# A change to a kernel

A Trainium2 kernel in raw Bass. Each change is traced through the code before it is run; then its result is given, and at the end why.

## The inputs

From the reference program:

~~~python
D_MODEL = 1024
BATCH = 1
SEQ = 1024
DEPTH = 1
DEC_BATCH = 8
DEC_SEQ = 1
PAST_LEN = 8192
PAGE_SIZE = 128
MLA_HEADS = 8
MLA_NOPE = 64
MLA_ROPE = 32
MLA_VDIM = 64
Q_LORA = 384
KV_LORA = 256
HG_HEADS = 4
HG_DK = 128
HG_DV = 128
HG_CHUNK = 32
MLA_WIDTH = MLA_HEADS * MLA_VDIM
HG_QK = HG_HEADS * HG_DK
HG_WIDTH = HG_HEADS * HG_DV
MIX_WIDTH = MLA_WIDTH + HG_WIDTH
OFF_CKV = Q_LORA
OFF_KR = OFF_CKV + KV_LORA
OFF_HG = OFF_KR + MLA_ROPE
IN_COLS = OFF_HG + 2 * HG_QK + 2 * HG_WIDTH
MEM_TOKENS = 256
MEM_HEADS = 4
MEM_HDIM = 128
D_FF = 2816
CONV_W = 3
Q_BLOCK = 128
ROPE_BASE = 10000.0
EPS = 1e-6
kernel_name = 'hybrid_mla_hgrn2_decode_step'
~~~

The reference program's inputs, by name, type and shape:

~~~text
x_prompt: float32 [1, 1024, 1024]
x_sample: float32 [8, 1, 1024]
mem_prompt: float32 [1, 256, 1024]
cache_ckv: float32 [1, 640, 128, 256]
cache_krope: float32 [1, 640, 128, 32]
page_table: int32 [8, 64]
cache_mem_k: float32 [1, 8, 256, 4, 128]
cache_mem_v: float32 [1, 8, 256, 4, 128]
state_hgrn: float32 [1, 8, 4, 128, 128]
state_conv: float32 [1, 8, 2, 2816]
norm_mix: float32 [1, 1024]
w_in: float32 [1, 1024, 2720]
norm_q: float32 [1, 384]
norm_kv: float32 [1, 256]
w_uq: float32 [1, 384, 8, 96]
w_uk: float32 [1, 256, 8, 64]
w_uv: float32 [1, 256, 8, 64]
hg_lb_raw: float32 [2, 512]
norm_hg: float32 [1, 128]
w_out: float32 [1, 1024, 1024]
norm_memx: float32 [1, 1024]
norm_mem: float32 [1, 1024]
w_mq: float32 [1, 1024, 4, 128]
w_mk: float32 [1, 1024, 4, 128]
w_mv: float32 [1, 1024, 4, 128]
w_mo: float32 [1, 4, 128, 1024]
norm_ffn: float32 [1, 1024]
w_up: float32 [1, 1024, 5632]
conv_w: float32 [1, 3, 2816]
conv_b: float32 [1, 2816]
w_down: float32 [1, 2816, 1024]
norm_final: float32 [1024]
~~~

## The kernel

This version passes the check below. Parts that the changes do not touch are left out, as marked.

~~~python
from contextlib import ExitStack
import numpy as np
import concourse.bass as bass
from concourse import mybir
ALU = mybir.AluOpType
ACT = mybir.ActivationFunctionType
AX = mybir.AxisListType.X
F32 = mybir.dt.float32
F32R = mybir.dt.float32r
I32 = mybir.dt.int32
U32 = mybir.dt.uint32
P = 128
D = 1024
KD = D // P
T = 1024
NT = T // P
NS = 8
TT = T + NS
NCH = 3
CH = TT // NCH
PAGE = 128
NPG = 64
H = 8
NOPE, ROPE, VD = 64, 32, 64
QK = NOPE + ROPE
QL, KVL = 384, 256
KQ, KV = QL // P, KVL // P
HG = 4
# ... lines 29 to 34 left out
MT = 256
# ... lines 36 to 43 left out
SCALE = float(QK) ** -0.5
MSCALE = float(P) ** -0.5
NEG = -1e30
GP = 16
NG = NPG // GP
# ... lines 49 to 52 left out
def build_program(nc, i, o):
    ctx = ExitStack()
    with ctx:
        top = [(nc.sbuf_base + 31) // 32 * 32]
        def at(name, shape, dt, off):
            return nc.alloc_sbuf_tensor_at(name, shape, dt, offset=off)
# ... lines 59 to 64 left out
        def place(start, end, *items):
            out = []
            for name, shape, dt in items:
                out.append(at(name, shape, dt, start))
                start += (size(shape) + 31) // 32 * 32
            assert start <= end, (items[-1][0], start - end)
            return out
        ident = keep("ident", [P, P])
        causal = keep("causal", [P, P])
        hmask = keep("hmask", [P, P], U32)
        ones = keep("ones", [P, P])
# ... lines 76 to 79 left out
        gains = keep("gains", [P, 56])
# ... lines 81 to 91 left out
        S0 = top[0]
        RB1 = keep("RB1", [P, TT])
        RB2 = keep("RB2", [P, TT])
        SQ = keep("SQ", [P, TT])
        SS = keep("SS", [P, TT])
        S1 = top[0]
        A0 = top[0]
        XH = keep("XH", [P, KD, TT], F32R)
        XL = keep("XL", [P, KD, TT], F32R)
        A1 = B0 = top[0]
        B1 = 229344
        PS = ctx.enter_context(nc.psum_tensor("PS", [P, 8, 512], F32))
        xstage = place(B0, B1, *[(f"xstage{n}", [P, D], F32) for n in range(4)])
        crow, cvrow, scrow = place(B0 + 4 * 4096, B1, ("crow", [54, P], F32), ("cvrow", [88, P], F32), ("scrow", [16, FF], F32))
        HGO, t1, v0, vtok = place(B0, B1, ("HGO", [P, HG, TT], F32), ("t1", [P, TT], F32), ("v0", [P, TT], F32), ("vtok", [P, NT, P], F32))
        t0, tqa, t2, ketok, U, Sst, AT, RM = place(
            B0 + (HG + 3) * TT * 4, B1, *[(n, [P, TT], F32) for n in ("t0", "tqa", "t2")], ("ketok", [P, NT, P], F32),
            ("U", [P, 4, 4, P], F32), ("Sst", [P, 17, P], F32), ("AT", [P, 2, 4, P], F32), ("RM", [P, P], F32))
        lbt, dec, smp = place(atail_at, atail_at + NF * 40, ("lbt", [P, 24], F32), ("dec", [P, 32], F32), ("smp", [P, 64], F32))
# ... lines 111 to 138 stand in the diff
        Ps = place(S0, S0 + 4128, *[(f"Ps{n}", [P, 512], F32) for n in range(2)])
        PTs = place(S0 + 2 * 4128, S0 + 3 * 4128, *[(f"PTs{n}", [P, 4, P], F32) for n in range(2)])
        dsm = at("dsm", [P, TT], F32, S0 + 4128)
# ... lines 142 to 171 left out
        def sem(name):
            return ctx.enter_context(nc.semaphore(name))
        psum_full = {"d": sem("dense_full"), "r": sem("rec_full")}
        freed = {n: sem(f"freed_{n}") for n in ("v", "s", "rv", "rs")}
# ... lines 176 to 179 left out
        hi_done, lo_done, sq_done, ss_done = sem("hi_done"), sem("lo_done"), sem("sq_done"), sem("ss_done")
        rstd_new, rstd_raw = sem("rstd_new"), sem("rstd_raw")
# ... lines 182 to 186 left out
        f_exp, f_den, f_rec, f_sig, f_new, f_log = [sem(n) for n in ("f_exp", "f_den", "f_rec", "f_sig", "f_new", "f_log")]
        b_new, b_exp, b_nexp, chain_new = [sem(n) for n in ("b_new", "b_exp", "b_nexp", "chain_new")]
        gate_new, g_exp, g_den, g_rec, qk_new = [sem(n) for n in ("gate_new", "g_exp", "g_den", "g_rec", "qk_new")]
        o_sq, o_ms, o_rstd = sem("o_sq"), sem("o_ms"), sem("o_rstd")
        os_ms, os_rstd, os_new = sem("os_ms"), sem("os_rstd"), sem("os_new")
        ones_set = sem("ones_set")
        wuk_in, qs_new, qz_new = sem("wuk_in"), sem("qs_new"), sem("qz_new")
        page_in = [sem(f"page_in{n}") for n in range(4)]
        part_zero, kr_turned, kp_turned, kp_used = [sem(n) for n in ("part_zero", "kr_turned", "kp_turned", "kp_used")]
        g_max, seq_w, seq_wd, seq_l, seq_o = sem("g_max"), sem("seq_w"), sem("seq_wd"), sem("seq_l"), sem("seq_o")
        c_new, c_exp, c_diff, c_fac, ls_new, lat_new = [sem(n) for n in ("c_new", "c_exp", "c_diff", "c_fac", "ls_new", "lat_new")]
        cat_hi, cat_lo = sem("cat_hi"), sem("cat_lo")
        mem_in, mk_out, mv_out = sem("mem_in"), sem("mk_out"), sem("mv_out")
        m_max, m_new, om_hi = sem("m_max"), sem("m_new"), sem("om_hi")
        sk_in, sv_in = [sem(f"sk_in{n}") for n in range(2)], sem("sv_in")
        qs_set, prod_done, s_max, s_exp, s_new2 = sem("qs_set"), sem("prod_done"), sem("s_max"), sem("s_exp"), sem("s_new2")
        ab_new, conv_new, conv_exp, act_new, act_hi, act_lo = [sem(n) for n in ("ab_new", "conv_new", "conv_exp", "act_new", "act_hi", "act_lo")]
        tail_out = sem("tail_out")
        y_out = [sem(f"y_out{n}") for n in range(4)]
# ... lines 206 to 212 stand in the diff
            before = [last_of[b] for b in banks if b in last_of]
            stream = "r" if by[0] == "r" else "d"
            nth[stream] += 1
            nth[by] += 1
            uses[key] = (nth[stream], banks, by, nth[by], before, stream)
            for b in banks:
                last_of[b] = (by, nth[by])
        dense_set = [0]
        def use_dense(key, by="v"):
            dense_set[0] ^= 1
            use(key, [3 * dense_set[0] + n for n in range(3)], by)
        def use_sums(key):
            use(key, [3 * (dense_set[0] ^ 1) + n for n in range(3)], "s")
        def use_stat(key):
            use(key, [6, 7], "s")
            use((key, "samples"), [6], "s")
        def full(eng, key):
            eng.wait_ge(psum_full[uses[key][5]], uses[key][0])
        def emptied(eng, key):
            eng.wait_ge(freed[uses[key][2]], uses[key][3])
        def bank(key, n=0):
            return PS[:, uses[key][1][n], :]
        def chunks(key, lo=0, hi=P, n=CH):
            b = uses[key][1]
            return PS[lo:hi, b[0]:b[0] + NCH, 0:n]
        def by3(ap):
            return ap.rearrange("p (c n) -> p c n", c=NCH)
        jobs, job_no = [], {}
        def job(name, k, pieces):
            job_no[name] = len(jobs)
            jobs.append((name, k, pieces))
        def cols(w, a, b):
            return w[:, a:b].rearrange("(k p) m -> p k m", p=P)
        w_in, w_uq = i["w_in"][0], i["w_uq"][0].rearrange("c h d -> c (h d)")
        w_uk, w_uv = i["w_uk"][0].rearrange("l h n -> l (h n)"), i["w_uv"][0].rearrange("l h n -> l (h n)")
        for h in range(HG):
# ... lines 249 to 263 stand in the diff
        w_mq, w_mk, w_mv = (i[n][0].rearrange("d h e -> d (h e)") for n in ("w_mq", "w_mk", "w_mv"))
        w_up, w_down = i["w_up"][0], i["w_down"][0]
        for c in range(KD):
            job(("out", c), KD, [(0, cols(w_out, c * P, c * P + P))])
# ... lines 268 to 292 left out
        hi_before, ss_before, a_, b_ = {}, {}, 0, 0
# ... lines 294 to 324 left out
        for h in range(HG):
            for name in ("f", "g", "q", "i"):
                use_dense((name, h))
# ... lines 328 to 353 stand in the diff
            use(("S", u), [2 * (h % 2)] if q < 4 else [2 * (h % 2), 2 * (h % 2) + 1], "s")
        plan_s(units[0]), plan_s(units[1])
        for n, u in enumerate(units):
# ... lines 357 to 456 left out
        def _(sp):
# ... lines 458 to 464 left out
            for name, n in (("norm_mix", 8), ("norm_memx", 8), ("norm_mem", 8), ("norm_ffn", 8), ("norm_final", 8),
                            ("norm_q", 3), ("norm_kv", 2), ("norm_hg", 1), ("hg_lb_raw", 8)):
                src = i[name] if name == "norm_final" else i[name].rearrange("a c -> (a c)")
                sp.dma_start(crow[row:row + n, :], src.rearrange("(k p) -> k p", p=P)).then_inc(consts_in, 16)
# ... lines 469 to 472 left out
            sp.dma_start(OTMP[0:GT, 0, 0:GP].bitcast(I32), i["page_table"].rearrange("b (g j) -> (b g) j", j=GP)).then_inc(consts_in, 16)
# ... lines 474 to 477 left out
            for j in range(2, len(jobs)):
                load_weight(sp, j)
                if j % 4 == 2 and 4 < j <= 4 * HG + 2:
                    h = j // 4 - 1
                    if h:
# ... lines 483 to 494 stand in the diff
                    for m in range(2):
                        sp.dma_start(mraw[m][:, :], i["mem_prompt"][0, m * P:m * P + P]).then_inc(mem_in, 16)
                if j == job_no[("mv", 3)]:
                    full(sp, ("mq", MH - 1))
                    for b in range(NS):
                        sp.dma_start(sV[b][:, :, :], i["cache_mem_v"][0, b].rearrange("(t p) h e -> p t (h e)", p=P)).then_inc(sv_in, 16)
# ... lines 501 to 507 stand in the diff
                emptied(sp, ("y", n, 0)), emptied(sp, ("y", n, 1))
# ... lines 509 to 516 left out
        def sequence_values(eng, step, b):
# ... lines 518 to 521 left out
            eng.tensor_tensor(Oacc[:, b, :], Og[:, 0, :], Og[:, 1, :], ALU.add).then_inc(seq_o, 1)
        @block.gpsimd
        def _(gp):
            steps = [0]
            def step(ins):
                steps[0] += 1
                ins.then_inc(pstep, 1)
                gp.wait_ge(pstep, steps[0])
            def split_weight(j):
# ... lines 531 to 534 left out
                hi, lo, raw = (r[j % 2][:, 0:k * P] for r in (whi, wlo, wraw))
# ... lines 536 to 558 left out
        def _(pe):
            def begin(key):
                for by, n in uses[key][4]:
                    pe.wait_ge(freed[by], n)
            def end(ins, stream="d"):
                ins.then_inc(psum_full[stream], 1)
            def dense(name, hi, lo, ready, n=CH, m=P, order=None, tile=lambda t: t, then=lambda t: None):
                j, k = job_no[name], jobs[job_no[name]][1]
                begin(name)
                pe.wait_ge(w_split, j + 1)
                wh, wl = wtile(whi, j), wtile(wlo, j)
                for t in order or range(k):
                    ready(t)
# ... lines 572 to 591 stand in the diff
                end(ins)
            def sample_sums(stage):
                key = ("stat_" + stage, "samples")
                begin(key)
                end(pe.matmul(bank(key)[:, 0:NS], ones[:, :], SS[:, T:TT], start=True, stop=True))
            def turn(key, tiles):
                begin(key)
                at_ = 0
                for tile in tiles:
                    w = tile.shape[0]
                    ins = pe.transpose(bank(key)[0:tile.shape[1], at_:at_ + w], tile, ident[0:w, 0:w])
                    at_ += w
                end(ins, uses[key][5])
# ... lines 605 to 617 left out
            def mix_ready(k):
# ... lines 619 to 678 left out
            def recurrence(h, slot):
# ... lines 680 to 709 left out
                elif slot == 29:
                    hg_sample_turn_out(h)
            for h in range(HG):
                for n, name in enumerate(("f", "g", "q", "i")):
                    dense((name, h), XH, XL, mix_ready, then=lambda t: recurrence(h - 1, 8 * n + t) if h
# ... lines 715 to 731 stand in the diff
                begin(key)
# ... lines 733 to 749 stand in the diff
                begin(key)
                w = (q + 1) * P
                for c0 in range(0, w, 512):
                    c1 = min(w, c0 + 512)
                    ins = pe.matmul(bank(key, c0 // 512)[:, 0:c1 - c0], qT[0:QK, h, q * P:q * P + P], kT[0:QK, h, c0:c1],
# ... lines 755 to 762 left out
            def attention_values(n, u):
# ... lines 764 to 766 left out
                for m in range(q + 1):
                    for hh in range(2):
# ... lines 769 to 771 left out
                        ins = pe.matmul(PS[r:r + 64, uses[key][1][0], 0:P], V[:, m, c:c + VD], PTr[hh][:, m, :],
                                        start=(m == 0), stop=(m == q), skip_group_check=True)
# ... lines 774 to 780 stand in the diff
                turn_probabilities(n, u)
# ... lines 782 to 796 left out
            def part_scores(g):
                begin(("pp", g, 0)), begin(("pp", g, 1))
                b, kr = g // NG, KRT[:, g % 2, :]
# ... lines 800 to 891 left out
            for h in range(MH):
                dense(("mq", h), BH, BL, lambda t: pe.wait_ge(lo_done, hi_before["memx"] + t + 1),
                      then=memory_turns if h == 1 else lambda t: None)
# ... lines 895 to 967 left out
            for kind, what in ffn_order():
                if kind == "up":
                    for name in ("a", "b"):
                        dense((name, what), BH, BL, lambda t: pe.wait_ge(lo_done, hi_before["ffn"] + t + 1),
                              then=lambda t: sample_sums("ffn") if (name, what, t) == ("b", 0, 0) else None)
# ... lines 973 to 987 left out
            for n in range(NT + 1):
                w = P if n < NT else NS
                for half in range(2):
                    key = ("y", n, half)
                    begin(key)
                    for k in range(4):
                        pe.wait_ge(hi_done, hi_before["final"] + 4 * half + k + 1)
# ... lines 995 to 997 left out
        def _(act):
            steps = [0]
            def step(ins):
                steps[0] += 1
                ins.then_inc(sstep, 1)
                act.wait_ge(sstep, steps[0])
            def rstd_rows(key, out, width):
                full(act, key)
                if key == "stat_mem":
                    src, var = bank(key)[:, 0:MT], SS[:, 0:MT]
                else:
                    src, var, = chunks(key), by3(SS[:, :])
                    out = by3(out)
# ... lines 1011 to 1021 stand in the diff
                emptied(act, key)
                step(act.activation(out, SS[:, :], ACT.Ln))
                act.activation(out, out, ACT.Exp, scale=-0.5).then_inc(rstd_raw, 1)
            def rstd(out, src, width, done):
                step(act.activation(out, src, ACT.Ln, bias=eps[0:out.shape[0], 0:1], scale=1.0 / width))
                act.activation(out, out, ACT.Exp, scale=-0.5).then_inc(done, 1)
            def split_and_square(stage, gain, src, hi, ready, n):
                for k in range(n):
                    ready(k)
                    act.activation(hi[:, k, :], src[:, k, :], ACT.Copy, scale=gains[:, gain + k:gain + k + 1]).then_inc(hi_done, 1)
                    if k:
                        if k > 1:
                            act.wait_ge(ss_done, ss_before[stage] + k - 1)
                        act.activation(SQ[:, 0:src.shape[2]], src[:, k, :], ACT.Square).then_inc(sq_done, 1)
                    else:
                        act.activation(SS[:, 0:src.shape[2]], src[:, k, :], ACT.Square).then_inc(sq_done, 1)
# ... lines 1038 to 1078 left out
            for h in range(HG + 1):
# ... lines 1080 to 1100 left out
                if here:
                    act.wait_ge(f_new, h + 1)
                    act.activation(t2[:, 0:T], t0[:, 0:T], ACT.Ln).then_inc(f_log, 1)
                    act.wait_ge(g_raw, h + 1)
                    act.activation(v0[:, :], HGO[:, h, :], ACT.Exp, scale=-1.0).then_inc(g_exp, 1)
                if h:
                    update_out(r, 1, 2), update_out(r, 1, 3)
                if here:
                    act.wait_ge(b_new, h + 1)
                    act.activation(t2[:, 0:T], t0[:, 0:T], ACT.Exp).then_inc(b_exp, 1)
                    act.activation(t0[:, 0:T], t0[:, 0:T], ACT.Exp, scale=-1.0).then_inc(b_nexp, 1)
# ... lines 1112 to 1115 left out
                if here:
                    if h:
# ... lines 1118 to 1157 stand in the diff
                act.wait_ge(p_max, n + 1)
# ... lines 1159 to 1161 left out
                act.activation(Pr[n % 2][:, 0:w], PS[:, b0:b0 + 2, :].rearrange("p b k -> p (b k)")[:, 0:w], ACT.Exp,
                               bias=small[:, 96 + n % 4:97 + n % 4], accum_out=small[:, 100 + n % 4:101 + n % 4]).then_inc(freed["s"], 1)
            emptied(act, "ckvs")
            exp_scores(0, units[0])
            exp_scores(1, units[1])
# ... lines 1167 to 1172 stand in the diff
                act.activation(PTr[n % 2][:, 0:m, :].rearrange("p m q -> p (m q)"), bank(("pt", u, 0))[:, 0:m * P], ACT.Copy).then_inc(freed["s"], 1)
                if n + 2 < len(units):
                    exp_scores(n + 2, units[n + 2])
# ... lines 1176 to 1184 stand in the diff
                act.activation(out, src, ACT.Copy).then_inc(freed["s"], 1)
            for n in (0, 2):
                copy_out(("wk", n), wukT[0:NOPE, 2 * n:2 * n + 2, :].rearrange("p h l -> p (h l)"), bank(("wk", n))[0:NOPE, :])
# ... lines 1188 to 1190 left out
            def group_exp(g):
# ... lines 1192 to 1194 left out
                act.activation(Ps[g % 2][:, :].rearrange("p (t r c) -> p r t c", t=4, r=4),
                               bank(("ps", g)).rearrange("p (r t c) -> p r t c", t=4, r=4), ACT.Exp, bias=nmax[:, g:g + 1], accum_out=lsum[:, g:g + 1])\
                   .then_inc(freed["s"], 1)
            def sequence_weights(b):
# ... lines 1199 to 1202 left out
                act.activation(wgt, nmax[:, NG * b:NG * b + NG], ACT.Exp, bias=nmS[:, b:b + 1], scale=-1.0).then_inc(seq_wd, 1)
# ... lines 1204 to 1224 left out
            for n in range(KD):
# ... lines 1226 to 1228 left out
                src = MO[:, t, :] if t < 4 else HGO[:, t - 4, :]
# ... lines 1230 to 1303 left out
        def _(ve):
            steps = [0]
            def step(ins):
                steps[0] += 1
                ins.then_inc(vstep, 1)
                ve.wait_ge(vstep, steps[0])
# ... lines 1310 to 1316 left out
            def take_now(ins, by="v"):
                take(ins, by)
                ve.wait_ge(freed[by], taken[by])
# ... lines 1320 to 1345 left out
            split_no, added = [0], [0]
            def split_and_sum(gain, src, hi, lo, n, before=lambda k: None):
                w = src.shape[2]
                for k in range(n):
                    before(k)
                    split_no[0] += 1
                    ve.wait_ge(hi_done, split_no[0])
                    if lo is not None:
                        ve.scalar_tensor_tensor(out=lo[:, k, :], in0=src[:, k, :], scalar=gains[:, gain + k:gain + k + 1],
                                                in1=hi[:, k, :], op0=ALU.mult, op1=ALU.subtract).then_inc(lo_done, 1)
                    ve.wait_ge(sq_done, split_no[0])
                    if k:
                        if k > 1:
                            ve.wait_ge(ss_done, added[0])
                        added[0] += 1
                        ve.tensor_tensor(SS[:, 0:w], SS[:, 0:w], SQ[:, 0:w], ALU.add).then_inc(ss_done, 1)
# ... lines 1362 to 1367 left out
            def refine(key, r, w=TT):
                if (key, "samples") in uses:
                    raw[0] += 1
                    ve.wait_ge(rstd_raw, raw[0])
                else:
                    emptied(ve, key)
                var, r = SS[:, 0:w], r[:, 0:w]
                step(ve.scalar_tensor_tensor(out=var, in0=var, scalar=-0.5, in1=r, op0=ALU.mult, op1=ALU.mult))
                step(ve.tensor_tensor(var, var, r, ALU.mult))
                ve.scalar_tensor_tensor(out=r, in0=var, scalar=1.5, in1=r, op0=ALU.add, op1=ALU.mult).then_inc(rstd_new, 1)
                refined[0] += 1
                ve.wait_ge(rstd_new, refined[0])
            refined = [0]
            def scaled(key, out, r):
                full(ve, key)
                take_now(ve.tensor_tensor(by3(out), chunks(key), by3(r), ALU.mult))
# ... lines 1384 to 1467 left out
            def hg_sample_out(h):
# ... lines 1469 to 1475 left out
                ve.tensor_reduce(OTMP[0:NS, 2, 0:1], OTMP[0:NS, 1, :], AX, ALU.add).then_inc(os_ms, 1)
# ... lines 1477 to 1485 left out
            for h in range(HG + 1):
                r, here = h - 1, h < HG
                if h:
                    scaled(("i", r), v0[:, :], RB1[:, :])
                    hg_scores(r, 0)
                    hg_scores(r, 1)
                if here:
                    scaled(("f", h), t0[:, :], RB1[:, :])
# ... lines 1494 to 1500 stand in the diff
                    hg_sample_states(r)
# ... lines 1502 to 1506 left out
                if here:
                    hg_inputs(h)
# ... lines 1509 to 1515 stand in the diff
                    hg_denominator(h, v0, g_exp, g_den)
                    hg_sums(h)
                if h:
                    hg_chain(r, 1)
                    hg_sample_out(r)
# ... lines 1521 to 1526 stand in the diff
                if here:
# ... lines 1528 to 1530 left out
                if here:
# ... lines 1532 to 1573 stand in the diff
            def softmax_max(n, u):
# ... lines 1575 to 1692 left out
            for n in range(KD):
                t = (n + 4) % KD
                src = MO[:, t, :] if t < 4 else HGO[:, t - 4, :]
                ve.wait_ge(cat_hi, n + 1)
                ve.tensor_tensor(CLo[:, t, :], src, CHi[:, t, :], ALU.subtract).then_inc(cat_lo, 1)
            def residual(name):
                def add(k):
# ... lines 1700 to 1835 left out
    ins, outs = {}, {}
    for name, a in arrays.items():
        ins[name] = nc.dram_tensor(f"in_{name}_dram", a.shape, mybir.dt.from_np(a.dtype), kind="ExternalInput").ap()
# ... lines 1839 to 1843 left out
~~~

## The check

Each version is built for the chip and then run in the instruction-level simulator with its race detector on. The run must end, and the outputs must be finite and agree with the reference within bounds. A version can fail by a data race, a semaphore race, a deadlock, NaN or inf, wrong values, a read of memory that it has not written, or a refusal by the build. The simulator fills memory that was never written with NaN and refuses most reads of bytes that still belong to an earlier tile. The race detector takes semaphore waits and drains, with what follows from them, as order. Queue order serves between TensorE's matmuls and transposes, except in the row-tile case below; on another engine it does not order a compute instruction's write after an earlier compute instruction's read, whatever the distance. It also counts as data races, when nothing orders them, two engines on one PSUM bank and 32-partition quadrant, reads included; two matmuls from different row tiles of one tiling mode into one bank and quadrant; and two Pool instructions in which different Q7 cores both read or both write the same 16 partitions, the cores being counted from each operand's start partition. A wait on an engine's compute instruction covers its earlier compute instructions. Most reads of SBUF or PSUM bytes last written under another tensor's name are refused, padding included.

## Change 1, to the kernel above

~~~diff
--- before.py
+++ after.py
@@ -111,28 +111,31 @@
         tq = [tqa, SQ]
         SB = at("SB", [P, NS, P], F32, S0 + 4128)
         OTMP = at("OTMP", [P, NS, P], F32, S0 + 3 * 4128)
-        (ckvT, trig, cqr, cqh, cql) = place(
-            B0 + HG * TT * 4, B1, ("ckvT", [P, KV, TT], F32), ("trig", [P, TT], F32),
-            ("cqr", [P, KQ, TT], F32), ("cqh", [P, KQ, TT], F32R), ("cql", [P, KQ, TT], F32R))
+        (cqr, ckvT, trig, cqh, cql) = place(
+            B0 + HG * TT * 4, B1, ("cqr", [P, KQ, TT], F32), ("ckvT", [P, KV, TT], F32), ("trig", [P, TT], F32),
+            ("cqh", [P, KQ, TT], F32R), ("cql", [P, KQ, TT], F32R))
         R1 = B0 + HG * TT * 4
-        Q0 = R1 + KV * TT * 4 + TT * 4
-        V, ckh, ckl = place(Q0, B1, ("V", [P, NT, 512], F32), ("ckh", [P, KV, TT], F32R),
-                               ("ckl", [P, KV, TT], F32R))
-        ckvo, kro = place(Q0 + 16384, B1, ("ckvo", [P, NT + 1, KVL], F32), ("kro", [P, NT + 1, ROPE], F32))
-        MO, PT1 = place(Q0 + 16384, B1, ("MO", [P, 4, TT], F32), ("PT1", [P, NT, P], F32))
+        Q0 = R1 + KQ * TT * 4
+        ckh, ckl0 = place(R1, Q0, ("ckh", [P, KV, TT], F32R), ("ckl0", [P, TT], F32R))
         Pr = place(R1, Q0, *[(f"Pr{n}", [P, T], F32) for n in range(2)])
         PT0, = place(R1 + KV * TT * 4, Q0, ("PT0", [P, NT, P], F32))
+        MO, V, PT1 = place(Q0, B1, ("MO", [P, 4, TT], F32), ("V", [P, NT, 512], F32), ("PT1", [P, NT, P], F32))
+        V1 = Q0 + 4 * TT * 4
+        kro, ckvos = place(V1 + 16384, B1, ("kro", [P, NT + 1, ROPE], F32), ("ckvos", [NS, KVL], F32))
+        ckvo, = place(S0, S0 + 2 * 4128, ("ckvo", [P, NT, KVL], F32))
         PTr = [PT0, PT1]
         qT, kT = place(A0, A1, ("qT", [P, H, TT], F32), ("kT", [P, H, TT], F32))
+        cos4, sin4, ropeA = (at(n, [P, TT], F32, A0 + (H + 4 + k) * TT * 4) for k, n in enumerate(("cos4", "sin4", "ropeA")))
+        ckl1 = at("ckl1", [P, TT], F32R, A0 + (2 * H - 1) * TT * 4)
+        ropeB, ckl = RB1, [ckl0, ckl1]
         wuv = at("wuv", [P, KV, 512], F32, S0 + 3 * 4128)
         wuk = at("wuk", [P, KV, 512], F32, S0 + 2 * 4128)
         rc0, rk0, rc1, rk1, rc2, rk2, Oacc, qlat, qr, sel32 = place(
             A0, A1, *[x for n in range(3) for x in ((f"rc{n}", [P, GP, KVL], F32), (f"rk{n}", [P, GP, ROPE], F32))],
             ("Oacc", [P, NS, KVL], F32), ("qlat", [P, KV, NS, H], F32), ("qr", [P, NS, H], F32), ("sel32", [P, 32], F32))
-        pieces, qlatR, rc3, rk3 = place(R1, Q0 + 16384, ("pieces", [P, 4, 512], F32), ("qlatR", [P, 2 * KV * 2, NS, H], F32),
-                                      ("rc3", [P, GP, KVL], F32), ("rk3", [P, GP, ROPE], F32))
+        pieces, qlatR, rk3 = place(R1, Q0, ("pieces", [P, 4, 512], F32), ("qlatR", [P, 2 * KV * 2, NS, H], F32), ("rk3", [P, GP, ROPE], F32))
+        rc3, Og = place(V1, B1, ("rc3", [P, GP, KVL], F32), ("Og", [P, NG, KVL], F32))
         rc, rk = [rc0, rc1, rc2, rc3], [rk0, rk1, rk2, rk3]
-        Og, = place(Q0 + 16384 + 4 * TT * 4, B1, ("Og", [P, NG, KVL], F32))
         KPT = at("KPT", [P, KSLOTS, 1024], F32, W0)
         KRT = at("KRT", [P, 2, 512], F32, W0 + KSLOTS * 4096)
         wukT = at("wukT", [P, H, KVL], F32, R1)
@@ -206,7 +209,7 @@
         cs_out = sem("cs_out")
         trig_in, wuv_in, ckv_out, kr_out = sem("trig_in"), sem("wuv_in"), sem("ckv_out"), sem("kr_out")
         kv_sq, kv_sum, kv_new, kv_hi, kv_lo, krT_new = [sem(n) for n in ("kv_sq", "kv_sum", "kv_new", "kv_hi", "kv_lo", "krT_new")]
-        trigq_new, q_new, krk_new = sem("trigq_new"), sem("q_new"), sem("krk_new")
+        trig4_in, cq_new, q_new, krk_new = sem("trig4_in"), sem("cq_new"), sem("q_new"), sem("krk_new")
         p_max, p_new = sem("p_max"), sem("p_new")
         uses, nth, last_of = {}, {"d": 0, "r": 0, "v": 0, "s": 0, "rv": 0, "rs": 0}, {}
         def use(key, banks, by):
@@ -249,15 +252,18 @@
             for n, name in enumerate(("f", "g", "q", "i")):
                 base = OFF_HG + {"q": 0, "f": 512, "i": 1024, "g": 1536}[name] + h * P
                 job((name, h), KD, [(0, cols(w_in, base, base + P))])
+        for c in range(KQ):
+            job(("cq", c), KD, [(0, cols(w_in, c * P, (c + 1) * P))])
         for c in range(KV):
             job(("ckv", c), KD, [(0, cols(w_in, OFF_CKV + c * P, OFF_CKV + (c + 1) * P))])
         job("kr", KD, [(0, cols(w_in, OFF_KR - NOPE, OFF_KR + ROPE)), (96, cols(w_in, OFF_KR + 16, OFF_KR + 32)),
                        (112, cols(w_in, OFF_KR, OFF_KR + 16))])
-        for c in range(KQ):
-            job(("cq", c), KD, [(0, cols(w_in, c * P, (c + 1) * P))])
-        for h in range(H):
-            job(("uq", h), KQ, [(0, cols(w_uq, h * QK, h * QK + QK)), (96, cols(w_uq, h * QK + 80, h * QK + 96)),
-                                (112, cols(w_uq, h * QK + 64, h * QK + 80))])
+        for p2 in range(H // 2):
+            job(("un", p2), KQ, [(64 * n, cols(w_uq, h * QK, h * QK + NOPE)) for n, h in enumerate((2 * p2, 2 * p2 + 1))])
+        for g in range(2):
+            at64 = [h * QK + NOPE for h in range(4 * g, 4 * g + 4)]
+            job(("ur", g), KQ, [(32 * n, cols(w_uq, a, a + 32)) for n, a in enumerate(at64)])
+            job(("us", g), KQ, [(32 * n + 16 * m, cols(w_uq, a + 16 - 16 * m, a + 32 - 16 * m)) for n, a in enumerate(at64) for m in range(2)])
         for p2 in range(H // 2):
             job(("uk", p2), KV, [(0, cols(w_uk, p2 * P, p2 * P + P))])
         w_out, w_mo = i["w_out"][0], i["w_mo"][0].rearrange("h e d -> (h e) d")
@@ -328,26 +334,25 @@
                 if (name, h) == ("f", 0):
                     use_stat("stat_mix")
             plan_recurrence(h)
-        for c in range(KV):
-            use_dense(("ckv", c))
+        for name in (("cq", 0), ("cq", 1), ("cq", 2), ("ckv", 0)):
+            use_dense(name)
+        use_stat("stat_q")
+        use_dense(("ckv", 1))
         use_dense("kr")
-        use_dense(("cq", 0))
-        use_dense(("cq", 1))
-        use_dense("stat_kv", "s")
-        use_dense(("cq", 2))
-        for h in range(H):
-            use_dense(("uq", h))
-            if h == 0:
-                use_sums("stat_q")
-        for n in range(NT):
-            use(("v", n), [6 + n % 2], "s")
+        use(("stat_kv"), [6, 7], "s")
+        use_dense(("un", 0), "s")
+        use(("stat_kv", "samples"), [6], "s")
+        for p2 in range(1, H // 2):
+            use_dense(("un", p2), "s")
+        for g in range(2):
+            use_dense(("ur", g)), use_dense(("us", g))
         for p2 in range(H // 2):
             use_dense(("uk", p2), "s")
-        for n in range(0, NT, 2):
-            use(("ckvo", n), [6], "v")
-        use("kro", [7], "s")
-        use("ckvs", [6], "v")
-        use("krs", [7], "s")
+        rows_out = [("ckvo", 0), ("ckvo", 2), ("ckvo", 4), ("ckvo", 6), "kro", "ckvs", "krs"]
+        for n in range(NT):
+            use(("v", n), [6], "s")
+            if n < len(rows_out):
+                use(rows_out[n], [7], "s" if rows_out[n] in ("kro", "krs") else "v")
         units = [(q, h) for q in range(NT) for h in range(H)]
         def plan_s(u):
             q, h = u
@@ -483,12 +488,11 @@
                         sp.wait_ge(sb_out, 16 * h)
                         full(sp, ("so", h - 1, 1))
                     sp.dma_start(SB[:, :, :], i["state_hgrn"][0, :, h].rearrange("b k v -> k b v")).then_inc(sb_in, 16)
-                if j == job_no[("cq", 2)]:
+                if j == job_no["kr"]:
                     full(sp, ("o", HG - 1, 1))
                     sp.dma_start(trig[0:64, :], i["trig"]).then_inc(trig_in, 16)
                 if j == job_no[("uk", H // 2 - 1)]:
-                    full(sp, ("uq", H - 1))
-                    sp.wait_ge(q_new, H)
+                    sp.wait_ge(rstd_new, 3)
                     sp.dma_start(wuk[:, :, :], cols(w_uk, 0, H * NOPE)).then_inc(wuk_in, 16)
                 if j == job_no[("mq", 0)]:
                     full(sp, ("out", KD - 1))
@@ -501,7 +505,12 @@
                         if b >= 2:
                             emptied(sp, ("qb", b - 2))
                         sp.dma_start(sK[b % 2][:, :, :], i["cache_mem_k"][0, b].rearrange("(t p) h e -> p t (h e)", p=P)).then_inc(sk_in[b % 2], 16)
-                if j == job_no[("uq", 2)]:
+                if j == job_no[("un", 3)]:
+                    full(sp, "kr")
+                    for r in range(4):
+                        sp.dma_start(cos4[32 * r:32 * r + 32, :], i["trig"][0:32, :]).then_inc(trig4_in, 16)
+                        sp.dma_start(sin4[32 * r:32 * r + 32, :], i["trig"][32:64, :]).then_inc(trig4_in, 16)
+                if j == job_no[("us", 1)]:
                     sp.wait_ge(rstd_new, 3)
                     sp.dma_start(wuv[:, :, :], cols(w_uv, 0, H * VD)).then_inc(wuv_in, 16)
             for n in range(NT + 1):
@@ -572,20 +581,19 @@
                     first, last = (order or range(k))[0], (order or range(k))[-1]
                     for c in range(len(uses[name][1])):
                         out, s = bank(name, c)[0:m, 0:n], slice(c * n, c * n + n)
+                        low = lo[t][:, s] if isinstance(lo, list) else lo[:, tile(t), s]
                         pe.matmul(out, wh[:, t, 0:m], hi[:, tile(t), s], start=(t == first), stop=False)
-                        pe.matmul(out, wh[:, t, 0:m], lo[:, tile(t), s], start=False, stop=False)
+                        pe.matmul(out, wh[:, t, 0:m], low, start=False, stop=False)
                         ins = pe.matmul(out, wl[:, t, 0:m], hi[:, tile(t), s], start=False, stop=(t == last))
                     if t == last:
                         end(ins)
                     then(t)
-            def column_sums(key, src):
-                begin(key)
-                for c in range(NCH):
-                    ins = pe.matmul(bank(key, c)[:, 0:CH], ones[:, :], src[:, c * CH:c * CH + CH], start=True, stop=True)
-                end(ins)
             def prompt_sums(stage):
                 key = "stat_" + stage
-                pe.wait_ge(ss_done, ss_before[stage] + KD - 1)
+                if stage == "kv":
+                    pe.wait_ge(kv_sum, 1)
+                else:
+                    pe.wait_ge(ss_done, ss_before[stage] + (KQ if stage == "q" else KD) - 1)
                 begin(key)
                 for c in range(2):
                     ins = pe.matmul(bank(key, c), ones[:, :], SS[:, c * 512:c * 512 + 512], start=True, stop=True)
@@ -715,17 +723,19 @@
                           else sample_sums("mix") if (name, t) == ("g", 0) else None)
                     if (name, h) == ("f", 0):
                         prompt_sums("mix")
-            for n, name in enumerate((("ckv", 0), ("ckv", 1), "kr", ("cq", 0))):
+            for n, name in enumerate((("cq", 0), ("cq", 1), ("cq", 2), ("ckv", 0))):
                 dense(name, XH, XL, mix_ready, then=lambda t: recurrence(HG - 1, 8 * n + t))
-            dense(("cq", 1), XH, XL, mix_ready)
-            pe.wait_ge(kv_sum, 1)
-            column_sums("stat_kv", SS)
-            dense(("cq", 2), XH, XL, mix_ready)
-            for h in range(H):
-                dense(("uq", h), cqh, cql, lambda t: pe.wait_ge(lo_done, hi_before["q"] + t + 1))
-                if h == 0:
-                    pe.wait_ge(ss_done, ss_before["q"] + KQ - 1)
-                    column_sums("stat_q", SS)
+            dense(("ckv", 1), XH, XL, mix_ready, then=lambda t: prompt_sums("q") if t == 2 else sample_sums("q") if t == 4 else None)
+            dense("kr", XH, XL, mix_ready)
+            def q_ready(t):
+                pe.wait_ge(lo_done, hi_before["q"] + t + 1)
+            for p2 in range(H // 2):
+                dense(("un", p2), cqh, cql, q_ready, then=lambda t: prompt_sums("kv") if (p2, t) == (0, 0) else sample_sums("kv") if (p2, t) == (1, 0) else None)
+            for g in range(2):
+                dense(("ur", g), cqh, cql, q_ready)
+                dense(("us", g), cqh, cql, q_ready)
+            for p2 in range(H // 2):
+                dense(("uk", p2), ckh, ckl, lambda t: pe.wait_ge(kv_lo, t + 1))
             pe.wait_ge(wuv_in, 16)
             for n in range(NT):
                 key = ("v", n)
@@ -733,17 +743,18 @@
                 for c in range(KV):
                     ins = pe.matmul(bank(key), ckvT[:, c, n * P:n * P + P], wuv[:, c, :], start=(c == 0), stop=(c == KV - 1))
                 end(ins)
-            for p2 in range(H // 2):
-                dense(("uk", p2), ckh, ckl, lambda t: pe.wait_ge(kv_lo, t + 1))
-            for n in range(0, NT, 2):
-                turn(("ckvo", n), [ckvT[:, c, m * P:m * P + P] for m in (n, n + 1) for c in range(KV)])
-            begin("kro")
-            for n in range(NT):
-                ins = pe.transpose(bank("kro")[:, n * ROPE:n * ROPE + ROPE], trig[96:P, n * P:n * P + P], ident[96:P, 96:P])
-            end(ins)
-            turn("ckvs", [ckvT[:, c, T:TT] for c in range(KV)])
-            begin("krs")
-            end(pe.transpose(bank("krs")[0:NS, 0:ROPE], trig[96:P, T:TT], ident[96:P, 96:P]))
+                if n < 4:
+                    turn(("ckvo", 2 * n), [ckvT[:, c, m * P:m * P + P] for m in (2 * n, 2 * n + 1) for c in range(KV)])
+                elif n == 4:
+                    begin("kro")
+                    for m in range(NT):
+                        ins = pe.transpose(bank("kro")[:, m * ROPE:m * ROPE + ROPE], trig[96:P, m * P:m * P + P], ident[96:P, 96:P])
+                    end(ins)
+                elif n == 5:
+                    turn("ckvs", [ckvT[:, c, T:TT] for c in range(KV)])
+                elif n == 6:
+                    begin("krs")
+                    end(pe.transpose(bank("krs")[0:NS, 0:ROPE], trig[96:P, T:TT], ident[96:P, 96:P]))
             def attention_scores(u):
                 q, h = u
                 key = ("S", u)
@@ -774,7 +785,7 @@
                 end(ins)
             emptied(pe, ("uk", H // 2 - 1))
             pe.wait_ge(krk_new, 1)
-            pe.wait_ge(q_new, H)
+            pe.wait_ge(q_new, 2)
             attention_scores(units[0])
             attention_scores(units[1])
             for n, u in enumerate(units):
@@ -1011,11 +1022,12 @@
                 act.activation(var, src, ACT.Identity, bias=eps[:, 0:1], scale=1.0 / width)
                 step(act.activation(out, src, ACT.Ln, bias=eps[:, 0:1], scale=1.0 / width))
                 act.activation(out, out, ACT.Exp, scale=-0.5).then_inc(freed["s"], 1)
-            def rstd_columns(stage, out, width):
+            def rstd_columns(stage, out, width, between=lambda: None):
                 key = "stat_" + stage
                 full(act, key)
                 b = uses[key][1][0]
                 act.activation(SS[:, 0:T], PS[:, b:b + 2, :].rearrange("p b n -> p (b n)"), ACT.Identity, bias=eps[:, 0:1], scale=1.0 / width).then_inc(freed["s"], 1)
+                between()
                 key = (key, "samples")
                 full(act, key)
                 act.activation(SS[:, T:TT], bank(key)[:, 0:NS], ACT.Identity, bias=eps[:, 0:1], scale=1.0 / width).then_inc(freed["s"], 1)
@@ -1118,40 +1130,63 @@
                         full(act, ("o", r, 1))
                     reciprocal_seed(tq[(h + 1) % 2][:, :], v0[:, :], g_den, g_rec, h + 1)
             emptied(act, ("sot", HG - 1))
-            for c in range(KV):
-                emptied(act, ("ckv", c))
-                act.activation((SS, SQ)[c][:, :], ckvT[:, c, :], ACT.Square).then_inc(kv_sq, 1)
+            act.activation(SS[:, :], cqr[:, 0, :], ACT.Square).then_inc(sq_done, 1)
+            act.activation(SQ[:, :], cqr[:, 1, :], ACT.Square).then_inc(sq_done, 1)
+            act.wait_ge(ss_done, ss_before["q"] + 1)
+            act.activation(SQ[:, :], cqr[:, 2, :], ACT.Square).then_inc(sq_done, 1)
+            act.wait_ge(ss_done, ss_before["q"] + 2)
+            emptied(act, ("ckv", 0))
+            act.activation(SQ[:, :], ckvT[:, 0, :], ACT.Square).then_inc(kv_sq, 1)
             act.wait_ge(sb_out, 16 * HG)
             act.wait_ge(hst_out, 16 * HG)
-            rstd_rows("stat_kv", RB2[:, :], KVL)
+            rstd_columns("q", RB2[:, :], QL)
             act.wait_ge(rstd_new, 2)
-            split_and_square("q", 40, cqr, cqh, lambda k: emptied(act, ("cq", k)), KQ)
-            rstd_rows("stat_q", RB1[:, :], QL)
-            act.wait_ge(krT_new, 1)
-            for h in range(H):
-                ins = act.activation(kT[NOPE:QK, h, :], trig[96:P, :], ACT.Copy)
-            ins.then_inc(krk_new, 1)
-            full(act, ("uq", H - 1))
-            for c in range(KV):
-                act.activation(ckh[:, c, :], ckvT[:, c, :], ACT.Copy).then_inc(kv_hi, 1)
-            for n in range(NT):
-                full(act, ("v", n))
-                act.activation(V[:, n, :], bank(("v", n)), ACT.Copy).then_inc(freed["s"], 1)
-            for p2 in range(H // 2):
+            emptied(act, ("ckv", 1))
+            act.activation(SS[:, :], ckvT[:, 1, :], ACT.Square).then_inc(kv_sq, 1)
+            for k in range(KQ):
+                act.wait_ge(cq_new, k + 1)
+                act.activation(cqh[:, k, :], cqr[:, k, :], ACT.Copy, scale=gains[:, 40 + k:41 + k]).then_inc(hi_done, 1)
+            def nope_out(p2):
+                key = ("un", p2)
+                full(act, key)
+                act.activation(by3(qT[0:NOPE, 2 * p2, :]), chunks(key, 0, 64), ACT.Copy, scale=SCALE)
+                act.activation(by3(qT[0:NOPE, 2 * p2 + 1, :]), chunks(key, 64, P), ACT.Copy, scale=SCALE).then_inc(freed["s"], 1)
+            def rope_keys(heads):
+                for h in heads:
+                    ins = act.activation(kT[NOPE:QK, h, :], trig[96:P, :], ACT.Copy)
+                return ins
+            def keys_out(p2):
                 key = ("uk", p2)
                 full(act, key)
                 act.activation(by3(kT[0:NOPE, 2 * p2, :]), chunks(key, 0, 64), ACT.Copy)
                 act.activation(by3(kT[0:NOPE, 2 * p2 + 1, :]), chunks(key, 64, P), ACT.Copy).then_inc(freed["s"], 1)
-            full(act, "kro")
-            act.activation(kro[:, 0:NT, :].rearrange("p n r -> p (n r)"), bank("kro")[:, 0:NT * ROPE], ACT.Copy).then_inc(freed["s"], 1)
-            full(act, "krs")
-            act.activation(kro[0:NS, NT, :], bank("krs")[0:NS, 0:ROPE], ACT.Copy).then_inc(freed["s"], 1)
+            rstd_columns("kv", RB2[:, :], KVL, lambda: nope_out(0))
+            for p2 in range(1, H // 2):
+                nope_out(p2)
+            for c in range(KV):
+                act.wait_ge(kv_new, c + 1)
+                act.activation(ckh[:, c, :], ckvT[:, c, :], ACT.Copy).then_inc(kv_hi, 1)
+            act.wait_ge(krT_new, 1)
+            rope_keys(range(4))
+            keys_out(0), keys_out(1)
+            act.wait_ge(q_new, 2)
+            keys_out(2), keys_out(3)
+            rope_keys(range(4, H)).then_inc(krk_new, 1)
+            for n in range(NT):
+                full(act, ("v", n))
+                act.activation(V[:, n, :], bank(("v", n)), ACT.Copy).then_inc(freed["s"], 1)
+                if n == 4:
+                    full(act, "kro")
+                    act.activation(kro[:, 0:NT, :].rearrange("p n r -> p (n r)"), bank("kro")[:, 0:NT * ROPE], ACT.Copy).then_inc(freed["s"], 1)
+                if n == 6:
+                    full(act, "krs")
+                    act.activation(kro[0:NS, NT, :], bank("krs")[0:NS, 0:ROPE], ACT.Copy).then_inc(freed["s"], 1)
             emptied(act, "krs")
             act.dma_start(o["krope_prompt"][0, 0].rearrange("(n p) r -> p n r", p=P), kro[:, 0:NT, :]).then_inc(kr_out, 16)
             act.dma_start(o["krope_sample"][0, :, 0], kro[0:NS, NT, :]).then_inc(kr_out, 16)
             emptied(act, "ckvs")
-            act.dma_start(o["ckv_prompt"][0, 0].rearrange("(n p) l -> p n l", p=P), ckvo[:, 0:NT, :]).then_inc(ckv_out, 16)
-            act.dma_start(o["ckv_sample"][0, :, 0], ckvo[0:NS, NT, :]).then_inc(ckv_out, 16)
+            act.dma_start(o["ckv_prompt"][0, 0].rearrange("(n p) l -> p n l", p=P), ckvo[:, :, :]).then_inc(ckv_out, 16)
+            act.dma_start(o["ckv_sample"][0, :, 0], ckvos[:, :]).then_inc(ckv_out, 16)
             def exp_scores(n, u):
                 q, h = u
                 w = (q + 1) * P
@@ -1167,6 +1202,9 @@
             for n, u in enumerate(units):
                 q, h = u
                 m = min(q + 1, 4)
+                if n == 1:
+                    act.wait_ge(kr_out, 32)
+                    act.wait_ge(ckv_out, 32)
                 full(act, ("pt", u, 0))
                 if n >= 2:
                     full(act, ("po", units[n - 2][0], units[n - 2][1] // 2))
@@ -1176,9 +1214,6 @@
                 if h % 2:
                     key = ("po", q, h // 2)
                     full(act, key)
-                    if n == 1:
-                        act.wait_ge(kr_out, 32)
-                        act.wait_ge(ckv_out, 32)
                     act.activation(MO[:, h // 2, q * P:q * P + P], bank(key)[:, 0:P], ACT.Copy).then_inc(freed["s"], 1)
             def copy_out(key, out, src):
                 full(act, key)
@@ -1494,7 +1529,7 @@
                     ve.tensor_copy(smp[:, 0:1], t0[:, 0:1]).then_inc(f_raw, 1)
                     hg_denominator(h, t0, f_exp, f_den)
                 else:
-                    scaled(("ckv", 0), ckvT[:, 0, :], RB1[:, :])
+                    scaled(("cq", 0), cqr[:, 0, :], RB1[:, :])
                 if h:
                     hg_sample_rows(r)
                     hg_chain(r, 0)
@@ -1509,7 +1544,7 @@
                     scaled(("g", h), HGO[:, h, :], RB1[:, :])
                     ve.tensor_copy(smp[:, 1:2], HGO[:, h, 0:1]).then_inc(g_raw, 1)
                 else:
-                    scaled(("ckv", 1), ckvT[:, 1, :], RB1[:, :])
+                    scaled(("cq", 1), cqr[:, 1, :], RB1[:, :])
                 if h:
                     hg_gated(r, 0)
                 if here:
@@ -1521,6 +1556,8 @@
                     hg_mean_square(r, 1)
                 if here:
                     scaled(("q", h), tq[h % 2][:, :], RB1[:, :])
+                else:
+                    scaled(("cq", 2), cqr[:, 2, :], RB1[:, :])
                 if h:
                     hg_norm(r, 1)
                     hg_sample_norm(r)
@@ -1532,42 +1569,59 @@
                     hg_gate(h)
                 if h:
                     hg_sample_gated(r)
+            base = split_no[0]
+            split_no[0] += KQ
+            for k in range(1, KQ):
+                ve.wait_ge(sq_done, base + k + 1)
+                if k > 1:
+                    ve.wait_ge(ss_done, added[0])
+                added[0] += 1
+                ve.tensor_tensor(SS[:, :], SS[:, :], SQ[:, :], ALU.add).then_inc(ss_done, 1)
+            scaled(("ckv", 0), ckvT[:, 0, :], RB1[:, :])
+            refine("stat_q", RB2)
+            for k in range(KQ):
+                ve.tensor_tensor(cqr[:, k, :], cqr[:, k, :], RB2[:, :], ALU.mult).then_inc(cq_new, 1)
+            scaled(("ckv", 1), ckvT[:, 1, :], RB1[:, :])
+            ve.wait_ge(cq_new, KQ)
+            for k in range(KQ):
+                ve.wait_ge(hi_done, base + k + 1)
+                ve.scalar_tensor_tensor(out=cql[:, k, :], in0=cqr[:, k, :], scalar=gains[:, 40 + k:41 + k], in1=cqh[:, k, :],
+                                        op0=ALU.mult, op1=ALU.subtract).then_inc(lo_done, 1)
+            ve.wait_ge(kv_sq, 2)
+            ve.tensor_tensor(SS[:, :], SS[:, :], SQ[:, :], ALU.add).then_inc(kv_sum, 1)
             full(ve, "kr")
             ve.wait_ge(trig_in, 16)
             ve.tensor_tensor(by3(trig[96:P, :]), chunks("kr", 64, 96), by3(trig[0:32, :]), ALU.mult)
+            ve.wait_ge(lo_done, hi_before["q"] + KQ)
             take_now(ve.tensor_tensor(by3(cqr[96:P, 2, :]), chunks("kr", 96, P), by3(trig[32:64, :]), ALU.mult))
             step(ve.tensor_tensor(trig[96:P, :], trig[96:P, :], cqr[96:P, 2, :], ALU.add))
             ve.tensor_tensor(trig[96:P, :], trig[96:P, :], RB1[96:P, :], ALU.mult).then_inc(krT_new, 1)
-            scaled(("cq", 0), cqr[:, 0, :], RB1[:, :])
-            ve.wait_ge(kv_sq, 2)
-            ve.tensor_tensor(SS[:, :], SS[:, :], SQ[:, :], ALU.add).then_inc(kv_sum, 1)
-            scaled(("cq", 1), cqr[:, 1, :], RB1[:, :])
             refine("stat_kv", RB2)
             for c in range(KV):
                 ve.scalar_tensor_tensor(out=ckvT[:, c, :], in0=ckvT[:, c, :], scalar=gains[:, 43 + c:44 + c], in1=RB2[:, :],
                                         op0=ALU.mult, op1=ALU.mult).then_inc(kv_new, 1)
-            scaled(("cq", 2), cqr[:, 2, :], RB1[:, :])
-            split_and_sum(40, cqr, cqh, cql, KQ)
-            refine("stat_q", RB1)
-            step(ve.scalar_tensor_tensor(out=trig[0:64, :], in0=trig[0:64, :], scalar=SCALE, in1=RB1[0:64, :], op0=ALU.mult, op1=ALU.mult))
-            for h in range(H):
-                key = ("uq", h)
-                full(ve, key)
-                ve.scalar_tensor_tensor(out=by3(qT[0:64, h, :]), in0=chunks(key, 0, 64), scalar=SCALE, in1=by3(RB1[0:64, :]),
-                                        op0=ALU.mult, op1=ALU.mult)
-                ve.tensor_tensor(by3(qT[64:96, h, :]), chunks(key, 64, 96), by3(trig[0:32, :]), ALU.mult)
-                take_now(ve.tensor_tensor(by3(SQ[64:96, :]), chunks(key, 96, P), by3(trig[32:64, :]), ALU.mult))
-                ve.tensor_tensor(qT[64:96, h, :], qT[64:96, h, :], SQ[64:96, :], ALU.add).then_inc(q_new, 1)
-                ve.wait_ge(q_new, h + 1)
             for c in range(KV):
                 ve.wait_ge(kv_hi, c + 1)
-                ve.tensor_tensor(ckl[:, c, :], ckvT[:, c, :], ckh[:, c, :], ALU.subtract).then_inc(kv_lo, 1)
+                ve.tensor_tensor(ckl[c][:, :], ckvT[:, c, :], ckh[:, c, :], ALU.subtract).then_inc(kv_lo, 1)
+            ve.wait_ge(trig4_in, 8 * 16)
+            ve.wait_ge(krT_new, 1)
+            for g in range(2):
+                for name, trigs, out in (("ur", cos4, ropeA), ("us", sin4, ropeB)):
+                    full(ve, (name, g))
+                    take_now(ve.scalar_tensor_tensor(out=by3(out[:, :]), in0=chunks((name, g)), scalar=SCALE, in1=by3(trigs[:, :]),
+                                                     op0=ALU.mult, op1=ALU.mult))
+                for n in range(4):
+                    r = slice(32 * n, 32 * n + 32)
+                    ins = ve.tensor_tensor(qT[64:96, 4 * g + n, :], ropeA[r, :], ropeB[r, :], ALU.add)
+                ins.then_inc(q_new, 1)
+                ve.wait_ge(q_new, g + 1)
             for n in range(0, NT, 2):
                 key = ("ckvo", n)
                 full(ve, key)
                 take(ve.tensor_copy(ckvo[:, n:n + 2, :].rearrange("p n l -> p (n l)"), bank(key)))
             full(ve, "ckvs")
-            take_now(ve.tensor_copy(ckvo[0:NS, NT, :], bank("ckvs")[0:NS, 0:KVL]))
+            take_now(ve.tensor_copy(ckvos[:, :], bank("ckvs")[0:NS, 0:KVL]))
+            emptied(ve, ("un", H // 2 - 1))
             ve.tensor_copy(small[:, 0:16].rearrange("p (c b) -> p c b", c=KV), ckvT[:, :, T:TT])
             ve.tensor_copy(small[96:P, 16:24], trig[96:P, T:TT])
             step(ve.tensor_copy(small[0:QK, 24:88].rearrange("p (h b) -> p h b", h=H), qT[0:QK, :, T:TT]))
~~~

### Trace

1. Hunks in order.
 - Layout: `cqr` to R1, `ckvT` and `trig` after it; `ckh`/`ckl0` over `cqr`; `MO`, `V`, `PT1` reordered; `ckvo` in S0; `cos4`, `sin4`, `ropeA`, `ckl1` in the old `XL`; `ropeB` = `RB1`; `rc3` and `rk3` moved.
 - Semaphores: `trigq_new` out; `trig4_in`, `cq_new` in.
 - Jobs: `cq` first; `uq` becomes `un`, `ur`, `us`.
 - PSUM plan: `stat_q` and `stat_kv` in banks 6 and 7; `v` in 6, row outputs in 7.
 - SP: new gates for `trig`, `wuk`, `wuv`; eight table loads.
 - PE: list-valued `lo`, sums inside dense runs, `uk` before `v`.
 - ACT: squares, `nope_out`, `keys_out`, split rope keys, earlier output-DMA wait.
 - VE: `cq` scaled in the recurrence tail; q normalised before projection; rope in groups of four heads.

2. Bytes. TT*4 = 4128, and Q0 = R1 + 12384 before and after. `cqr` fills R1..Q0. From Q0: `ckvT` 0..8256, `trig` to 12384, `cqh` to 24768, `cql` to 37152, the same end as before. `MO` is 0..16512, `V` to 32896, `PT1` to 36992. `kro` and `ckvos` end at 35072. `ckvo` needs 8192 of 8256. `pieces`+`qlatR`+`rk3` = 12288 of 12384. Everything fits.

3. Do old recurrence buffers lose data? `cqr[2]` now lies on `vtok` and `trig` on `t2`. `scaled(("cq", 2), ...)` follows `hg_mean_square(r, 1)` and its own `full`; PE completes in order, but the mean-square body is left out. The `trig` DMA waits `full(sp, ("o", HG - 1, 1))`. Whether a later norm uses `t2` as scratch is in left-out lines. The printed uses of `t2` stand under `if here`, so none shows a conflict.

4. Does ACT read `cqr` before it is written? The first Square has only `emptied(act, ("sot", HG - 1))` ahead of it. PE turns that sample output at slot 29, after `cq 2` at slots 16 to 23. VE calls `hg_sample_gated(r)` after all three scalings. If that call frees `sot`, as the order suggests, the wait covers them; its body is left out.

5. Sum of squares for q. ACT writes SS, then SQ; VE adds at `sq_done` base+2; ACT waits `ss_done` +1 before SQ again; VE adds at base+3 after its own `ss_done`. ACT waits +2, then writes SQ = `ckvT[0]`² . SS is next written by ACT only after `rstd_new` 2, which follows VE's refinement. `cqr *= RB2` follows `sq_done` base+3, so the squares have read it. The suspicion of an overwritten operand closes.

6. PSUM counts. `stat_q` and its samples are planned before `ckv 1`; PE ends them at t = 2 and 4, before t = 7. `stat_kv` is planned before `un 0` and ends at t = 0 of 3; its samples are planned after `un 0` and end at t = 0 of `un 1`. On "s" ACT frees prompt, `un 0` (by `between`), samples: the planned order. The sample sums begin once the prompt bank is freed. Later, "s" runs v0..v4, kro, v5, v6, krs, v7 both in plan and on ACT; "v" runs ur0, us0, ur1, us1, four `ckvo`, ckvs.

7. Can it lock? PE in `un 0` waits `kv_sum`; VE needs `lo_done`, hence `hi_done`, hence `cq_new`, none of which needs `un`. ACT waits `un 0` before finishing `rstd_columns("kv")`, and `un 1` needs `kr` emptied by VE, which comes before VE's refinement. `refine` finds `("stat_kv", "samples")` and waits `rstd_raw` 3. PE's `ur 1` needs `ur 0` emptied; VE gets there after `kv_lo`, fed by ACT's `kv_hi`, which waits `kv_new` behind the `nope_out` calls, whose `un` runs PE ends before `ur 0`. SP at job 25 waits `kr` (job 21), and at 29 `rstd_new` 3, which needs jobs up to 23. There is no cycle.

8. `XL` reuse. `kT` heads 4, 5, 6, 7 are `cos4`, `sin4`, `ropeA`, `ckl1`. The table loads follow `full(sp, "kr")`, the last read of `XL`; VE wrote `ckl1` after its own `full(ve, "kr")`. ACT writes heads 4 to 7 after `q_new` 2, and head 7 also after `full` on `uk 3`, the last reader of `ckl1`. `nope_out` writes `qT` over `XH` after `un 0`, hence after `kr`. All closed.

9. `ckh`/`ckl0` over `cqr`. VE waits all of `lo_done` before using `cqr[96:P, 2]`, and `step` closes the read. ACT writes `ckh` after `kv_new`. PE's `kv_lo` t+1 carries both halves.

10. Rope values. `us` pieces put columns a+16..a+32 at 32n and a..a+16 at 32n+16, the same swap as the `kr` job. All 128 columns are written. Eight loads give 128, matching `8 * 16`. `ropeA[r]` and `ropeB[r]` start at partition 32n both, so the Trainium skill's two-input quadrant hang does not apply. PSUM is one input of the multiply only. `ropeB` overwrites `RB1` after `krT_new`; group 1 overwrites both after `q_new` 1. Normalising `cqr` first replaces the former RB1 factor, and SCALE is applied once to each part.

11. S0 and outputs. `ckvo` covers RB1 and RB2; VE's earlier reads end before `q_new` 2. `wuk` and `wuv` lie on SQ and SS, loaded after `rstd_new` 3, past all readers. `V` over `cqh`/`cql` is written after `full` on v, so after `us 1`. `PT1` covers `kro` and `ckvos`; ACT waits `kr_out` and `ckv_out` 32 at n = 1 before its first `PTr[1]` write. That move is needed and present.

12. `MO` over `ckvT`/`trig`. Its first write follows `po`, whose probabilities come from VE after the stepped `small` copies; PE's transposes precede scores. `trig`, last read by ACT's rope keys, is ordered by `krk_new`. The new `emptied(ve, ("un", H // 2 - 1))` guards VE's read of `qT`. `rc3` takes `V`'s bytes; its former place also overlapped `V` and `PT0`, but its load gate is left out.

13. No printed line yields a fault. The riskiest new access is ACT's write of `kT` heads 4 to 7 over the rope tables and `ckl1`; `act.wait_ge(q_new, 2)` with `full` on `uk 3` closes it. What remains is `t2` under the `trig` load, the `sot` cover and the `rc3` load gate, all resting on left-out lines. The forecast is a pass.

Verdict before the run: it passes the check (chance of passing: 73 in 100).

### Result

The version passed the check.

## Why change 1 passed

A near version deadlocked:

~~~text
DeadlockException: Deadlock detected!
simulate(): machine quiescent with 26 timeline(s) still parked — deadlock:
  core 0 I-16920: parked on SemWait { wait: SyncWait { sync_type: semaphore, id: 103, ant_name: Some("freed_s"), wait_mode: sem_ge_imm, wait_value: Some(16), wait_reg: None }, receive_overhead_ns: 8 }
  core 0 I-19201: parked on SemWait { wait: SyncWait { sync_type: semaphore, id: 121, ant_name: Some("rstd_raw"), wait_mode: sem_ge_imm, wait_value: Some(3), wait_reg: None }, receive_overhead_ns: 7 }
[cut]
~~~

From that version to this one:

~~~diff
--- before.py
+++ after.py
@@ -1023,9 +1023,10 @@
                 step(act.activation(out, src, ACT.Ln, bias=eps[:, 0:1], scale=1.0 / width))
                 act.activation(out, out, ACT.Exp, scale=-0.5).then_inc(freed["s"], 1)
-            def rstd_columns(stage, out, width):
+            def rstd_columns(stage, out, width, between=lambda: None):
                 key = "stat_" + stage
                 full(act, key)
                 b = uses[key][1][0]
                 act.activation(SS[:, 0:T], PS[:, b:b + 2, :].rearrange("p b n -> p (b n)"), ACT.Identity, bias=eps[:, 0:1], scale=1.0 / width).then_inc(freed["s"], 1)
+                between()
                 key = (key, "samples")
                 full(act, key)
@@ -1146,5 +1147,4 @@
                 act.wait_ge(cq_new, k + 1)
                 act.activation(cqh[:, k, :], cqr[:, k, :], ACT.Copy, scale=gains[:, 40 + k:41 + k]).then_inc(hi_done, 1)
-            rstd_columns("kv", RB2[:, :], KVL)
             def nope_out(p2):
                 key = ("un", p2)
@@ -1161,5 +1161,6 @@
                 act.activation(by3(kT[0:NOPE, 2 * p2, :]), chunks(key, 0, 64), ACT.Copy)
                 act.activation(by3(kT[0:NOPE, 2 * p2 + 1, :]), chunks(key, 64, P), ACT.Copy).then_inc(freed["s"], 1)
-            for p2 in range(H // 2):
+            rstd_columns("kv", RB2[:, :], KVL, lambda: nope_out(0))
+            for p2 in range(1, H // 2):
                 nope_out(p2)
             for c in range(KV):
~~~

The easiest place to break is the `freed["s"]` count. The plan puts `stat_kv`, then `("un", 0)`, then the `stat_kv` samples on `freed["s"]`. A counting semaphore records how many frees have come, not which ones, so ACT must free in that order. `between()` keeps it so: `lambda: nope_out(0)` runs after the prompt's free and before the samples' free.

The near version called `rstd_columns("kv", RB2[:, :], KVL)` whole, before any `nope_out`. Its samples' free was then one short of the planned value, because `("un", 0)` had not been freed. The next line, `emptied(act, key)`, waited for that value on ACT itself, and `nope_out(0)` came later in ACT's program, so ACT blocked its own free.

The message's wait on `freed_s` for 16 is likely this one; that makes `("un", 0)` number 15. The wait on `rstd_raw` for 3 is likely VE in `refine("stat_kv", RB2)`, since ACT's `Exp` that would raise it to 3 lies behind the stuck wait. The list of parked waits is cut.

The rule comes from the code: `uses[key]` fixes a count on one semaphore in `freed`, the one its `by` names, and `emptied` waits for it.

On a chip. No chip run of this version is shown, and a pass in the simulator leaves that open.

The trace in hindsight. Step 6 decided it: "ACT frees prompt, `un 0` (by `between`), samples: the planned order". It did not name the `emptied(act, key)` that would have waited on ACT itself, nor did step 7.

Step 5 is false in "SS is next written by ACT only after `rstd_new` 2": `rstd_columns("q", ...)` writes SS before that wait, its two parts ordered by `full` on the prompt sums and on the samples.

Step 12 is false in "`trig`, last read by ACT's rope keys": PE's `kro` and `krs` transposes and VE's copy of `trig[96:P, T:TT]` into `small` read it later. The order that the same step gives for the transposes and the `small` copies is what covers those reads.

Steps 3, 4 and 12 rested partly on left-out bodies. The pass settles for the simulator the doubts on `t2` under `trig`, on `sot` ahead of the first Square, and on the `rc3` load.

To carry over. When a change moves a PSUM use onto a counted free semaphore between two existing uses, compare the planned order with the engine's actual order of frees, and look for a wait by that engine on a count it has yet to supply.
